# A change to a kernel

A Trainium2 kernel in Tile for eight cores. Each change is traced through the code before it is run; then its result is given, and at the end why.

## The inputs

From the reference program:

~~~python
D_MODEL = 1024
BATCH = 1
SEQ = 256
DEPTH = 2
N_HEADS = 8
KV_HEADS = 2
GROUP = N_HEADS // KV_HEADS
HEAD_DIM = 64
Q_DIM = N_HEADS * HEAD_DIM
KV_DIM = KV_HEADS * HEAD_DIM
WINDOW = 128
BLOCK = 128
NUM_BUCKETS = 32
MAX_DISTANCE = 128
CONV_DIM = 512
CONV_WIDTH = 31
N_BRANCHES = 2
GATE_DIM = N_BRANCHES * D_MODEL
IN_DIM = Q_DIM + 2 * KV_DIM + 2 * CONV_DIM + GATE_DIM
D_FF = 2816
PLE_DIM = 256
NEG_INF = -1e9
kernel_name = "hybrid_gated_swa_conformer_encoder"
_drawn_inputs = setup_float32
def setup_float32(seed: int = 0) -> dict:
    key = jax.random.key(0)
    ks = jax.random.split(key, 26)
    f32 = jnp.float32
    def w(k, shape, fan_in):
        return jax.random.normal(k, shape, f32) * (fan_in ** -0.5)
    def gain(k, shape):
        return 1.0 + 0.02 * jax.random.normal(k, shape, f32)
    L, D = DEPTH, D_MODEL
    return {
        "x": jax.random.normal(ks[0], (BATCH, SEQ, D), f32),
        "p": jax.random.normal(ks[1], (DEPTH, BATCH, SEQ, PLE_DIM), f32),
        "rel_bias": 0.1 * jax.random.normal(ks[2], (NUM_BUCKETS, N_HEADS), f32),
        "norm_ffn1": gain(ks[3], (L, D)),
        "w_ffn1_in": w(ks[4], (L, D, 2 * D_FF), D),
        "w_ffn1_out": w(ks[5], (L, D_FF, D), D_FF),
        "norm_mix": gain(ks[6], (L, D)),
        "w_in": w(ks[7], (L, D, IN_DIM), D),
        "q_norm": gain(ks[8], (L, HEAD_DIM)),
        "k_norm": gain(ks[9], (L, HEAD_DIM)),
        "sink": 0.5 * jax.random.normal(ks[10], (L, N_HEADS), f32),
        "conv_w": w(ks[11], (L, CONV_WIDTH, CONV_DIM), CONV_WIDTH),
        "conv_b": 0.02 * jax.random.normal(ks[12], (L, CONV_DIM), f32),
        "conv_ln_g": gain(ks[13], (L, CONV_DIM)),
        "conv_ln_b": 0.02 * jax.random.normal(ks[14], (L, CONV_DIM), f32),
        "w_attn_out": w(ks[15], (L, Q_DIM, D), Q_DIM),
        "w_conv_out": w(ks[16], (L, CONV_DIM, D), CONV_DIM),
        "w_o": w(ks[17], (L, D, D), D),
        "norm_ffn2": gain(ks[18], (L, D)),
        "w_ffn2_in": w(ks[19], (L, D, 2 * D_FF), D),
        "w_ffn2_out": w(ks[20], (L, D_FF, D), D_FF),
        "norm_pe": gain(ks[21], (L, D)),
        "w_pe_gate": w(ks[22], (L, D, D), D),
        "w_pe_proj": w(ks[23], (L, PLE_DIM, D), PLE_DIM),
    }
def setup_float32(seed=0):
    import zlib
    import numpy as np
    out = dict(_drawn_inputs(seed))
    spreads = {}
    factors = {'rel_bias': 8.0,
     'norm_ffn1': 5.686,
     'norm_mix': 6.101,
     'q_norm': 8.0,
     'k_norm': 8.0,
     'sink': 8.0,
     'conv_b': 14.215,
     'conv_ln_g': 18.909,
     'conv_ln_b': 24.563,
     'norm_ffn2': 6.232,
     'norm_pe': 64.0}
    for name, (base, spread) in spreads.items():
        noise = np.random.default_rng([zlib.crc32(name.encode()), seed]).standard_normal(out[name].shape)
        drawn = base * np.exp(spread * noise) if base else spread * noise
        out[name] = __import__('jax').numpy.asarray(drawn.astype(out[name].dtype))
    for name, factor in factors.items():
        out[name] = (out[name] * factor).astype(out[name].dtype)
    return out
def setup_inputs():
    return {k: jnp.asarray(v).astype(jnp.bfloat16) for k, v in setup_float32(0).items()}
~~~

## The kernel

This version passes the check below. Parts that the changes do not touch are left out, as marked.

~~~python
import math
from concourse import bass, mybir
from concourse.masks import make_identity
F32 = mybir.dt.float32
BF = mybir.dt.bfloat16
H16 = mybir.dt.float16
ACTF = mybir.ActivationFunctionType
OP = mybir.AluOpType
AX = mybir.AxisListType
G = [list(range(8))]
AXES = ("core_a", "core_b", "hbm")
NEG = -1.0e9
L = 2
D = 1024
FF = 352
NH = 2
T = 256 // NH
C = T // 8
C2, K1, K0 = 0.37550057, -3.33447552, 4.99758791
MAGIC = 0x5F375A86
def input_shard_spec():
    return {
        "w_ffn1_out": (None, AXES, None),
        "w_ffn2_out": (None, AXES, None),
        "conv_w": (None, None, AXES),
        "conv_b": (None, AXES),
        "rel_bias": (None, AXES),
        "sink": (None, AXES),
    }
def bucket_ranges():
    large = [(8, 8, 11), (9, 12, 15), (10, 16, 22), (11, 23, 31), (12, 32, 45),
             (13, 46, 63), (14, 64, 90), (15, 91, 128)]
    res = []
    for n in range(8):
        res.append((n, -n, -n))
        if n:
            res.append((16 + n, n, n))
    for b, lo, hi in large:
        res.append((b, -hi, -lo))
        res.append((16 + b, lo, hi))
    return res
def kernel(tc, ins, outs):
    nc = tc.nc
    out = outs[0]
    with (
# ... lines 46 to 50 left out
        tc.tile_pool(name="dr", bufs=1, space=bass.MemoryType.DRAM) as dp,
        tc.manual_schedule(engines={mybir.EngineType.PE, mybir.EngineType.Activation, mybir.EngineType.DVE,
                                    mybir.EngineType.SP, mybir.EngineType.Pool}),
    ):
        def load(dst, src, eng=None):
            return (eng or nc.sync).dma_start(out=dst, in_=src)
        def big(name):
            return pp.tile([128, 512], F32, name=name, tag="big", bufs=3)
        def wide(name, dt=F32, w=512):
            return pp.tile([128, w], dt, name=name, tag="fo", bufs=2)
        def small(name, w=256):
            return pp.tile([128, 512], F32, name=name, tag="sm", bufs=2)[:, 0:w]
        def tpt(name, w, dt=H16):
            return pp.tile([128, w], dt, name=name, tag="tp", bufs=1)
        xt = cp.tile([128, 2, D], BF, name="xt")
        for j in range(2):
            load(xt[:, j, :], ins["x"][0, j * 128:(j + 1) * 128, :], nc.scalar)
        grow = cp.tile([80, 128], BF, name="grow")
# ... lines 69 to 71 left out
        def ld_g(i, eng):
            load(grow[goff[i]:goff[i + 1], :], gsrc[i], eng)
# ... lines 74 to 77 left out
        wz = cp.tile([128, 256], BF, name="wz")
        nc.vector.memset(wz[:], 0.0)
        def warm(n):
            t = pp.tile([128, 512], F32, name="warm", tag="tp", bufs=1)
            for i in range(n):
                nc.tensor.matmul(t[:, 0:256], wz[:, 0:128], wz[:], start=True, stop=True)
        warm(12)
        ident = cp.tile([128, 128], BF, name="ident")
        make_identity(nc, ident[:])
        flip = cp.tile([128, 128], BF, name="flip")
# ... lines 88 to 90 left out
        RX = []
        def bufs(nm, shape, dt=H16, n=NH):
            return [ap_.tile(shape, dt, name=f"{nm}{h}", tag=f"{nm}{h}") for h in range(n)]
# ... lines 94 to 100 left out
        fin = ap_.tile([64, 8, D], BF, name="fin")
# ... lines 102 to 108 left out
        def sem(t):
            return left.pop()
        W = {}
        PIECES = {}
        def w_cols(name, key, layer, pieces, width):
            t = wp.tile([128, 8, width], BF, name=f"{name}{layer}", tag=name, bufs=1)
# ... lines 115 to 126 left out
        def w_rows(name, key, layer, kt, nk=1):
            t = wp.tile([128, kt, D], BF, name=f"{name}{layer}", tag=name, bufs=1)
            src = ins[key][layer]
            full = src.shape[0] // 128
            lst = []
            for k in range(0, full, nk):
                n = min(nk, full - k)
                lst.append((t[:, k:k + n, :], src[k * 128:(k + n) * 128, :].rearrange("(k p) f -> p k f", p=128)))
            if full < kt:
                rem = src.shape[0] - full * 128
                lst.append((t[0:rem, full, :], src[full * 128:, :]))
            W[name, layer], PIECES[name, layer] = t, lst
        def declare(name, l):
            if name in ("f1i", "f2i"):
                w_cols(name, f"w_ffn{name[1]}_in", l, [(pid * FF, FF), (pid * FF + 2816, FF)], 2 * FF)
            elif name == "win":
                w_cols("win", "w_in", l, [(pid * 64, 64), (kv * 64 + 512, 64), (pid * 64 + 768, 64),
                                          (kv * 64 + 640, 64), (pid * 64 + 1280, 64), (pid * 256 + 1792, 256)], 576)
            else:
                key, kt = dict(f1o=("w_ffn1_out", 3), f2o=("w_ffn2_out", 3), wao=("w_attn_out", 4), wco=("w_conv_out", 4),
                               wo=("w_o", 8), wpp=("w_pe_proj", 2), wpg=("w_pe_gate", 8))[name]
                w_rows(name, key, l, kt)
        stream = [(name, l) for l in range(L) for name in ("f1i", "f1o", "win", "wao", "wco", "wo", "f2i", "wpp", "f2o", "wpg")]
        rest = []
        def fetch(n, gate=None):
            for i in range(n):
                if not rest:
                    declare(*stream[0])
                    rest.extend(PIECES[stream.pop(0)])
                d = load(*rest.pop(0))
                if i == 0 and gate is not None:
                    tc.add_manual_dep(
                        d.ins, gate.ins.name,
                        mybir.DependencyInfo(mybir.DependencyClass.Sync, mybir.DependencyReason.DATA),
                        reason="weights queue behind the exchange")
        fetch(8 + 3)
        xo = cp.tile([32, D], BF, name="xo")
        for h in range(NH):
            load(xo[h * C:(h + 1) * C, :], ins["x"][0, bass.ds(pid * C + h * T, C), :])
        rb = cp.tile([33, 1], BF, name="rb")
# ... lines 167 to 170 left out
        bidx = cp.tile([33, 512], BF, name="bidx")
# ... lines 172 to 174 left out
        prow = cp.tile([33, 1], F32, name="prow")
        nc.gpsimd.iota(prow[:], pattern=[[0, 1]], base=0, channel_multiplier=1, allow_small_or_imprecise_dtypes=True)
        hot = cp.tile([33, 512], BF, name="hot")
        nc.gpsimd.tensor_scalar(hot[:], bidx[:], prow[:, 0:1], None, OP.is_equal)
        crow = cp.tile([36, 128], BF, name="crow")
# ... lines 180 to 188 left out
        sinkb = cp.tile([128, L], BF, name="sinkb")
        load(sinkb[:], ins["sink"].rearrange("l o -> o l").to_broadcast([128, L]), nc.gpsimd)
        fetch(7)
        po = cp.tile([32, L, 256], BF, name="po")
# ... lines 193 to 195 left out
        def const(name, v, w=1, dt=F32):
            t = cp.tile([128, w], dt, name=name)
            nc.vector.memset(t[:], v)
            return t
# ... lines 200 to 206 left out
        ident_f = cp.tile([128, 128], F32, name="ident_f")
        nc.vector.tensor_copy(ident_f[:], ident[:])
        ident_q = cp.tile([128, 128], F32, name="ident_q")
        nc.vector.tensor_scalar_mul(ident_q[:], ident[:], 0.25)
        ident16 = cp.tile([128, 128], H16, name="ident16")
        nc.vector.tensor_copy(ident16[:], ident[:])
        i2 = cp.tile([128, 128], BF, name="i2")
# ... lines 214 to 216 left out
        xT = [ap_.tile([128, 8, 8, C], H16, name=f"xT_{h}") for h in range(NH)]
        tps, rs0 = [], []
        ss = cp.tile([128, 2], F32, name="ss")
        ones_f = const("ones_f", 1.0, 128)
        for h in range(NH):
# ... lines 222 to 225 left out
            if h == 0:
                gps0 = tpt("gps0", 96, BF)
                nc.tensor.transpose(gps0[:, 0:16], grow[0:16, :], ident[0:16, 0:16])
                g0 = cp.tile([128, 16], F32, name="g0")
                nc.vector.tensor_scalar_mul(g0[:], gps0[:, 0:16], C2 / 8.0)
            sq = tp.tile([128, D], BF, name="sq0", tag="snd", bufs=2)
            nc.scalar.activation(sq[:], xt[:, h, :], ACTF.Square, scale=1.0 / 32.0, accum_out=ss[:, h:h + 1])
        def x_gain(h):
            v = tps[h][:].rearrange("p (k r c) -> p k r c", k=8, c=C)
            for q in range(2):
                nc.vector.tensor_tensor(
                    xT[h][:, :, 4 * q:4 * q + 4, :].rearrange("p r k c -> p k r c"), v[:, 4 * q:4 * q + 4],
                    g0[:, 4 * q:4 * q + 4].unsqueeze(2).unsqueeze(3).to_broadcast([128, 4, 8, C]), OP.mult)
        toep = cp.tile([128, 384], BF, name="toep")
        def bias_strip(hot):
            sps = tpt("sps", 512, F32)
            nc.tensor.matmul(sps[0:1, :], rb[:], hot[:], start=True, stop=True)
            strip = cp.tile([1, 512], BF, name="strip")
            nc.scalar.copy(strip[:], sps[0:1, :])
            sdr = dp.tile([1, 512], BF, name="sdr")
            load(sdr[:], strip[:], nc.gpsimd)
            return lambda: load(toep[:], bass.AP(sdr[:].tensor, sdr[:].offset, [[1, 128], [1, 384]]), nc.gpsimd)
        def x_rows():
            x, r = (tp.tile([128, 2], F32, name=nm, bufs=1) for nm in ("msx", "rsx"))
            nc.vector.tensor_scalar_add(x[:], ss[:], 1e-6)
            for step in rsqrt_steps(r[:], x[:], 2, 1, "rx", 1):
                step()
            dg = []
            for h in range(NH):
                d = tp.tile([128, 128], F32, name=f"rdg{h}", bufs=1)
                nc.vector.tensor_scalar_mul(d[:], ident_f[:], r[:, h:h + 1])
                dg.append(d)
            return dg
        def x_scale(dg):
            ps = small("rsp")
            for h in range(NH):
                nc.tensor.matmul(ps[:, h * T:(h + 1) * T], ones_f[:], dg[h][:], start=True, stop=True)
            for h in range(NH):
                r = tp.tile([128, 8, C], F32, name=f"rs0_{h}", bufs=1)
                nc.scalar.copy(r[:].rearrange("p r c -> p (r c)"), ps[:, h * T:(h + 1) * T])
                rs0.append(r)
        I32 = mybir.dt.int32
        def rsqrt_steps(out_, x, n, shift, nm, b=2):
            y, m, a, t = (tp.tile([128, n], F32, name=f"{nm}_{i}", bufs=b) for i in "ymat")
            return [
                lambda: nc.vector.tensor_scalar(y[:].bitcast(I32), x.bitcast(I32), -0.5, float(MAGIC + (shift << 23)), OP.mult, OP.add),
                lambda: nc.vector.tensor_tensor(m[:], y[:], y[:], OP.mult),
                lambda: nc.vector.scalar_tensor_tensor(a[:], m[:], 0.25 ** shift, x, OP.mult, OP.mult),
                lambda: nc.vector.scalar_tensor_tensor(t[:], a[:], K1, a[:], OP.add, OP.mult),
                lambda: nc.vector.scalar_tensor_tensor(out_, t[:], K0, y[:], OP.add, OP.mult)]
        def rsqrt_to(out_, x, n, shift, nm, b=2, between={}):
            for i, step in enumerate(rsqrt_steps(out_, x, n, shift, nm, b)):
                if i in between:
                    between[i]()
                op = step()
            return op
        res = [None] * NH
        def xchg(cc, dst_tile, dst, src, sem, pat):
            kw = dict(repeat="R p f -> S p R f") if pat == "ag" else dict(rearrange="R p S f -> S p R f")
            inc = cc.remote_dma_broadcast_einops(dst, src, remote_sem=sem, **kw)
            cc.wait_inc(sem, inc, acquire=[dst_tile[:]])
        class Ffn:
            def __init__(self, l, which, h, u, rs):
                self.wi, self.wo = W[f"f{which}i", l], W[f"f{which}o", l]
                self.u, self.rs, self.ps, self.gu, self.b = u, rs, {}, {}, {}
                self.hid = tp.tile([128, 3, T], H16, name="hid")
            def mm(self, m, parts=(0, 1), ks=range(8), tile=None):
                rows = 128 if m < 2 else 96
                if m not in self.ps:
                    self.ps[m] = (tile or big)("gu")
                for s in parts:
                    for k in ks:
                        nc.tensor.matmul(self.ps[m][0:rows, s * T:(s + 1) * T],
                                         self.wi[:, k, s * FF + m * 128:s * FF + m * 128 + rows],
                                         self.u[:, :, k, :], start=(k == 0 and s == 0), stop=(k == 7 and s == 1))
            def scale(self, m):
                rows = 128 if m < 2 else 96
                gu = tp.tile([128, 2, T], H16, name="gu")
                nc.vector.tensor_tensor(
                    gu[0:rows].rearrange("p s (r c) -> p s r c", c=C),
                    self.ps[m][0:rows, 0:2 * T].rearrange("p (s r c) -> p s r c", s=2, c=C),
                    self.rs[0:rows].unsqueeze(1).to_broadcast([rows, 2, 8, C]), OP.mult)
                th = tp.tile([128, T], H16, name="th")
                nc.scalar.activation(th[0:rows], gu[0:rows, 0, :], ACTF.Tanh, scale=2.0)
                b = tp.tile([128, T], H16, name="fb")
                nc.vector.tensor_tensor(b[0:rows], gu[0:rows, 0, :], gu[0:rows, 1, :], OP.mult)
                self.gu[m], self.b[m] = th, b
            def hidden(self, m):
                rows = 128 if m < 2 else 96
                nc.vector.scalar_tensor_tensor(self.hid[0:rows, m, :], self.gu[m][0:rows], 1.0, self.b[m][0:rows],
                                               OP.add, OP.mult)
            def out(self, m, tile=None):
                rows = 128 if m < 2 else 96
                if m == 0:
                    self.po = [(tile or wide)("fo") for _ in range(2)]
                for d in range(8):
                    nc.tensor.matmul(self.po[d // 4][:, (d % 4) * T:(d % 4 + 1) * T],
                                     self.wo[0:rows, m, d * 128:(d + 1) * 128], self.hid[0:rows, m, :],
                                     start=(m == 0 and d % 4 == 0), stop=(m == 2 and d % 4 == 3))
            def send(self, cc, sem, recv):
                snd = tp.tile([128, 8, 8, C], H16, name="snd", tag="snd", bufs=2)
                for q in range(2):
                    dst = snd[:, :, 4 * q:4 * q + 4, :].rearrange("p s e c -> p e s c")
                    src = self.po[q][:].rearrange("p (e s c) -> p e s c", e=4, c=C)
                    if q == 0:
                        nc.vector.tensor_copy(dst, src)
                    else:
                        op = nc.scalar.copy(dst, src)
                xchg(cc, recv, recv[:], snd[:].rearrange("p s k c -> p s (k c)"), sem, "a2a")
                return op
        def new_res(h):
            return ap_.tile([128, 8, C], F32, name=f"res{h}", tag=f"res{h}", bufs=2)
        def keep_res(h, hp, scale):
            r = new_res(h)
            nc.vector.tensor_scalar_mul(r[:], hp, scale)
            res[h] = r
        def reduce_start(h):
            ps = small("red")
            nc.tensor.matmul(ps[:, 0:T], ident_q[:], res[h][:].rearrange("p k c -> p (k c)"), start=True, stop=False)
            return ps
        def reduce_mm(ps, recv):
            for s in range(8):
                nc.tensor.matmul(ps[:, 0:T], ident[:], recv[:, s, :], start=False, stop=(s == 7))
            return ps[:, 0:T].rearrange("p (k c) -> p k c", c=C)
        done = {}
        def scaled(hp, g):
            hg = tp.tile([128, 8, C], H16, name="hg")
            done["hg"] = nc.vector.tensor_tensor(hg[:], hp, g.unsqueeze(2).to_broadcast([128, 8, C]), OP.mult)
            return hg
        def send_u(cc, hg, u, sem):
            xchg(cc, u, u[:].rearrange("p r k c -> p r (k c)"), hg[:].rearrange("p k c -> p (k c)"), sem, "ag")
        def squares(hp, scale):
            sq = tp.tile([128, 8, C], BF, name="sq")
            nc.scalar.activation(sq[:], hp, ACTF.Square, scale=scale)
            return sq
        def stat_mm(sql):
            ps = small("ms")
            for i, sq in enumerate(sql):
                for k in range(8):
                    done["ms"] = nc.tensor.matmul(ps[:, i * C:(i + 1) * C], ones_d[:], sq[:, k, :], start=(k == 0), stop=(k == 7))
            return ps
        def stat_ms(ps):
            st = tp.tile([128, 1, C], F32, name="stm")
            return st, nc.vector.tensor_scalar_add(st[:, 0, :], ps[:, 0:C], 1e-6)
        def stat(ps, n, shift):
            st = tp.tile([128, 2, n], F32, name="st")
            nc.vector.tensor_scalar_add(st[:, 1, :], ps[:, 0:n], 1e-6)
            op = rsqrt_to(st[:, 0, :], st[:, 1, :], n, shift, "rq")
            return st, op
        def stat_steps(ps, n, shift):
            st = tp.tile([128, 2, n], F32, name="st")
            return st, [lambda: nc.vector.tensor_scalar_add(st[:, 1, :], ps[:, 0:n], 1e-6)] + rsqrt_steps(
                st[:, 0, :], st[:, 1, :], n, shift, "rq")
        def send_s(cc, st, sbuf, sem):
            xchg(cc, sbuf, sbuf[:].rearrange("p r s c -> p r (s c)"), st[:, 0:1, :].rearrange("p s c -> p (s c)"), sem, "ag")
        def hview(ap):
            return ap.rearrange("p (h r c) -> p h r c", h=NH, c=C)
        def sview(snd, slot):
            return snd[:, :, slot, :].rearrange("p r (h c) -> p h r c", h=NH)
        class Mix:
            def __init__(self, l, u, s2):
                self.l, self.u, self.s2 = l, u, s2
                self.win = W["win", l]
                self.qk, self.vg, self.gp = big("qk"), big("vg"), big("gp")
                self.spec = dict(qk=(self.qk, 0, 0, 128), gat=(self.vg, 256, 256, 64), vv=(self.vg, 0, 128, 128),
                                 g0=(self.gp, 0, 320, 128), g1=(self.gp, 256, 448, 128))
                self.rsj = tp.tile([128, 256], F32, name="rsj", bufs=1)
                self.msb = tp.tile([128, 256], BF, name="msb", bufs=1)
                self.snd = tp.tile([128, 8, 4, 32], H16, name="msnd", bufs=1)
                def t(nm, n, dt=H16):
                    return tp.tile([n, 256], dt, name=nm, bufs=1)
                self.sq, self.rs, self.gaz, self.vvs = t("qsq", 128, BF), t("qrs", 128, F32), t("gaz", 64), t("vvs", 128)
                self.qk0 = tp.tile([128, T], F32, name="qk0", bufs=1)
                self.gac, self.gsg = t("gac", 64), t("gsg", 64)
                self.kn, self.qn, self.gz = t("kn", 64), t("qn", 64), [t(f"gz{i}", 128) for i in range(2)]
            def proj(self, which, h):
                ps, o, lo, n = self.spec[which]
                for k in range(8):
                    nc.tensor.matmul(ps[0:n, o + h * T:o + (h + 1) * T], self.win[:, k, lo:lo + n], self.u[h][:, :, k, :],
                                     start=(k == 0), stop=(k == 7))
            def mean_squares(self, h):
                nc.vector.tensor_copy(self.msb[:, h * T:(h + 1) * T].rearrange("p (r c) -> p r c", c=C), self.s2[h][:, :, 0, :])
            def scales(self, h):
                src = self.s2[h][:, :, 0, :]
                sl = slice(h * T, (h + 1) * T)
                lg = tp.tile([128, T], F32, name="lgj")
                nc.scalar.activation(lg[:].rearrange("p (r c) -> p r c", c=C), src, ACTF.Ln)
                nc.scalar.activation(self.rsj[:, sl], lg[:], ACTF.Exp, scale=-0.5, bias=lns[:])
            def bias(self):
                self.sc = [wide(f"s{j}") for j in range(2)]
                for j in range(2):
                    nc.tensor.matmul(self.sc[j][:, 256:257], ident[:], sinkb[:, self.l:self.l + 1], start=True, stop=True)
                    nc.tensor.matmul(self.sc[j][:, 0:256], flip[:], toep[:, 128:384] if j == 0 else toep[:, 0:256],
                                     start=True, stop=False)
            def keep_qk(self):
                nc.vector.tensor_copy(self.qk0[:], self.qk[:, 0:T])
            def square(self, h):
                sl = slice(h * T, (h + 1) * T)
                nc.scalar.activation(self.sq[:, sl], self.qk0[:] if h == 0 else self.qk[:, sl], ACTF.Square)
            def norm_mm(self, h):
                sl = slice(h * T, (h + 1) * T)
                self.nps = tpt("qms", 512, F32)
                nc.tensor.matmul(self.nps[:, 0:T], epsm[:], self.msb[:, sl], start=True, stop=False)
                nc.tensor.matmul(self.nps[:, 0:T], bd[:], self.sq[:, sl], start=False, stop=True)
            def norm_and_glu(self, h):
                sl = slice(h * T, (h + 1) * T)
                lg = tp.tile([128, T], F32, name="lg", bufs=1)
                nc.scalar.activation(lg[:], self.nps[:, 0:T], ACTF.Ln)
                e = tp.tile([64, T], F32, name="se")
                nc.scalar.activation(e[:], self.gac[:, sl], ACTF.Exp, scale=-1.0)
                nc.scalar.activation(self.rs[:, sl], lg[:], ACTF.Exp, scale=-0.5)
                ln = tp.tile([64, T], F32, name="sl")
                nc.scalar.activation(ln[:], e[:], ACTF.Ln, bias=1.0)
                nc.scalar.activation(self.gsg[:, sl], ln[:], ACTF.Exp, scale=-1.0)
            def glu_logits(self, h):
                sl = slice(h * T, (h + 1) * T)
                self.row_scaled(self.gaz, self.vg[:, 256:512], h)
                nc.vector.tensor_scalar_max(self.gac[:, sl], self.gaz[:, sl], -80.0)
            def glu(self, h):
                sl = slice(h * T, (h + 1) * T)
                o = 15 + h * T
                cpad = cpads[self.l]
                nc.vector.tensor_tensor(cpad[0:64, o:o + T], self.vvs[0:64, sl], self.gsg[:, sl], OP.mult)
                nc.vector.tensor_copy(cpad[64:128, o - 1:o + T - 1], cpad[0:64, o:o + T])
            def row_scaled(self, out_, ps, h):
                sl = slice(h * T, (h + 1) * T)
                n = out_.shape[0]
                nc.vector.tensor_tensor(out_[0:n, sl], ps[0:n, sl], self.rsj[0:n, sl], OP.mult)
            def values(self, h):
                self.row_scaled(self.vvs, self.vg[:, 0:256], h)
            def heads(self, h):
                sl = slice(h * T, (h + 1) * T)
                src = self.qk0[:] if h == 0 else self.qk[:, sl]
                for t, p0 in ((self.kn, 64), (self.qn, 0)):
                    nc.vector.scalar_tensor_tensor(t[:, sl], src[p0:p0 + 64, :], qkg[p0:p0 + 64, self.l:self.l + 1],
                                                   self.rs[p0:p0 + 64, sl], OP.mult, OP.mult)
            def finish(self, cc, sem, recv):
                l, snd, proj, sc, vvs = self.l, self.snd, self.proj, self.sc, self.vvs
                proj("qk", 1)
                self.square(1)
                self.scales(1)
                proj("gat", 1)
                self.norm_mm(1)
                proj("g1", 0)
                self.glu_logits(1)
                self.norm_and_glu(1)
                proj("vv", 1)
                self.heads(1)
                self.values(1)
                proj("g0", 1)
                for j in range(2):
                    nc.tensor.matmul(sc[j][:, 0:256], self.qn[:, j * 128:(j + 1) * 128], self.kn[:], start=False, stop=True)
                self.glu(1)
                vps = tpt("vps", 128)
                for j in range(2):
                    nc.tensor.transpose(vps[:, j * 64:(j + 1) * 64], vvs[64:128, j * 128:(j + 1) * 128], ident16[64:128, 64:128])
                mxs = [tp.tile([128, 3], F32, name="mx") for j in range(2)]
                pes, pns = [], []
                for j in range(2):
                    nc.vector.tensor_reduce(mxs[j][:, 0:1], sc[j][:, 0:257], AX.X, OP.max, negate=True)
                for j in range(2):
                    pe = tp.tile([128, 257], H16, name="pe")
                    nc.scalar.activation(pe[:], sc[j][:, 0:257], ACTF.Exp, bias=mxs[j][:, 0:1], accum_out=mxs[j][:, 1:2])
                    pes.append(pe)
                nc.scalar.preload_act_table_set("exp_and_others")
                cv = small("cv")
                def conv(js):
                    for j in js:
                        nc.tensor.matmul(cv[:], cw[l][:, j, :], cpads[l][:, 2 * j:2 * j + 256], start=(j == 0), stop=(j == 15))
                conv(range(0, 8))
                proj("g1", 1)
                vs = tp.tile([128, 2, 2, 64], H16, name="vs", bufs=1)
                nc.vector.tensor_copy(vs[:], vps[:].rearrange("p (a b) -> p a b", a=2).unsqueeze(2).to_broadcast([128, 2, 2, 64]))
                pT_ = tp.tile([128, 2, 256], H16, name="pT_", bufs=1)
                for j in range(2):
                    mx = mxs[j]
                    nc.vector.reciprocal(mx[:, 2:3], mx[:, 1:2])
                    pn = tp.tile([128, 256], H16, name="pn")
                    nc.vector.tensor_scalar_mul(pn[:], pes[j][:, 0:256], mx[:, 2:3])
                    pns.append(pn)
                for i in range(2):
                    nc.vector.tensor_tensor(self.gz[i][:], self.gp[:, 256 * i:256 * i + 256], self.rsj[:], OP.mult)
                    nc.scalar.activation(sview(snd, 2 + i), hview(self.gz[i][:]), ACTF.Tanh, scale=0.5)
                if l == 0:
                    conv_taps(0, range(14, 16), nc.vector)
                conv(range(8, 11))
                tps = tpt("ptp", 512)
                for j in range(2):
                    for kj in range(2):
                        o = kj * 256 + j * 128
                        nc.tensor.transpose(tps[:, o:o + 128], pns[j][:, kj * 128:(kj + 1) * 128], ident16[:])
                nc.vector.tensor_copy(pT_[:], tps[:].rearrange("p (a b) -> p a b", a=2))
                conv(range(11, 16))
                ops = small("ops")
                for kj in range(2):
                    nc.tensor.matmul(ops[:], vs[:, kj, :, :].rearrange("p a b -> p (a b)"), pT_[:, kj, :],
                                     start=(kj == 0), stop=(kj == 1))
                nc.scalar.activation(sview(snd, 1), hview(cv[:]), ACTF.Identity, bias=cT[:, 32 + l:33 + l])
                op = nc.vector.tensor_copy(sview(snd, 0), hview(ops[:]))
                xchg(cc, recv, recv[:].rearrange("p r s c -> p r (s c)"), snd[:].rearrange("p r s c -> p r (s c)"), sem, "a2a")
                return op
        def mix_out(l, rv):
            warm(10)
            sq = tp.tile([128, 8, 32], H16, name="csq", bufs=1)
            nc.scalar.activation(sq[:], rv[:, :, 1, :], ACTF.Square, scale=0.25)
            st = small("cst")
            for s in range(8):
# ... lines 533 to 536 left out
            om = tp.tile([128, 4, 32], H16, name="om", bufs=1)
# ... lines 538 to 544 left out
            mean = tp.tile([128, 32], F32, name="mean", bufs=1)
            m2 = tp.tile([128, 32], F32, name="m2", bufs=1)
            nc.vector.tensor_copy(mean[:], st[:, 0:32])
            nc.vector.tensor_tensor(m2[:], st[:, 0:32], mean[:], OP.mult)
            m2e = tp.tile([128, 32], F32, name="m2e", bufs=1)
            nc.vector.tensor_scalar_add(m2e[:], m2[:], -1e-5)
            var = tp.tile([128, 32], F32, name="var", bufs=1)
            nc.vector.scalar_tensor_tensor(var[:], st2[:, 0:32], 16.0, m2e[:], OP.mult, OP.subtract)
            rs = tp.tile([128, 32], F32, name="crs", bufs=1)
            dd = tp.tile([128, 4, 32], F32, name="dd", bufs=1)
            dg = tp.tile([128, 4, 32], F32, name="dg", bufs=1)
            for e in range(2):
                p0, p1 = 64 * e, 64 * e + 64
                nc.gpsimd.tensor_tensor(dd[p0:p1], rv[p0:p1, e:8:2, 1, :],
                                        mean[p0:p1, :].unsqueeze(1).to_broadcast([64, 4, 32]), OP.subtract)
            nc.gpsimd.tensor_tensor(dg[:], dd[:], gT[:, 64 + 4 * l:68 + 4 * l].unsqueeze(2).to_broadcast([128, 4, 32]), OP.mult)
            def gv(ap):
                return ap.rearrange("p (s e c) -> p s e c", e=2, c=32)
            m1 = tp.tile([128, 8, 32], H16, name="m1", bufs=1)
            def gate_attn(q):
                nc.vector.scalar_tensor_tensor(
                    m1[:, 4 * q:4 * q + 4, :].rearrange("p (s e) c -> p s e c", e=2), rv[:, 2 * q:2 * q + 2, 2:4, :], 1.0,
                    gv(ya[:, 128 * q:128 * q + 128]), OP.add, OP.mult)
            rsqrt_to(rs[:], var[:], 32, 0, "rc", 1, {3: lambda: gate_attn(0), 4: lambda: gate_attn(1)})
            z = tp.tile([128, 4, 32], F32, name="z", bufs=1)
            nc.vector.tensor_tensor(z[:], dg[:], rs[:].unsqueeze(1).to_broadcast([128, 4, 32]), OP.mult)
            zb = tp.tile([128, 4, 32], F32, name="zb", bufs=1)
            nc.vector.tensor_tensor(zb[:], z[:], gT[:, 72 + 4 * l:76 + 4 * l].unsqueeze(2).to_broadcast([128, 4, 32]), OP.add)
            sg = tp.tile([128, 4, 32], F32, name="zs", bufs=1)
            nc.scalar.activation(sg[:], zb[:], ACTF.Tanh, scale=2.0)
            cs = tp.tile([128, 4, 32], H16, name="cs", bufs=1)
            nc.vector.scalar_tensor_tensor(cs[:], sg[:], 1.0, zb[:], OP.add, OP.mult)
            ps = small("hps")
            for h in range(NH):
                nc.tensor.matmul(ps[:].rearrange("p (k c) -> p k c", c=32)[:, :, h * C:(h + 1) * C], ident_f[:], res[h][:],
                                 start=(h == 0), stop=False)
            def wo_mm(x, ks, last):
                for k in ks:
                    for d in range(8):
                        nc.tensor.matmul(ps[:, d * 32:(d + 1) * 32], W["wo", l][:, k, d * 128:(d + 1) * 128], x[:, k, :],
                                         start=False, stop=(last and k == 7 and d == 7))
            wo_mm(m1, range(8), False)
            warm(2)
            yc = [wide("yc") for q in range(2)]
            m2c = tp.tile([128, 8, 32], H16, name="m2c", bufs=1)
# ... lines 590 to 593 left out
            for q in range(2):
                nc.vector.scalar_tensor_tensor(
                    m2c[:, 4 * q:4 * q + 4, :].rearrange("p (s e) c -> p s e c", e=2), rv[:, 4 + 2 * q:6 + 2 * q, 2:4, :], 1.0,
                    gv(yc[q][:, 0:128]), OP.add, OP.mult)
                wo_mm(m2c, range(4 * q, 4 * q + 4), q == 1)
            hv = ps[:].rearrange("p (k c) -> p k c", c=32)
            return [hv[:, :, h * C:(h + 1) * C] for h in range(NH)]
        def pe_proj(l):
            ps = wide("prj")
            for d in range(8):
                for k in range(2):
                    nc.tensor.matmul(ps[:, d * 32:(d + 1) * 32], W["wpp", l][:, k, d * 128:(d + 1) * 128], pT[:, l, k, :],
                                     start=(k == 0), stop=(k == 1))
            t = cp.tile([128, 8, 32], F32, name=f"proj{l}")
            nc.scalar.mul(t[:].rearrange("p k c -> p (k c)"), ps[:, 0:256], 0.5)
            return t
        def pe_mm(l, hg, ps=None, ds=range(8)):
            ps = ps or big("zps")
            for d in ds:
                for k in range(8):
                    nc.tensor.matmul(ps[:, d * C:(d + 1) * C], W["wpg", l][:, k, d * 128:(d + 1) * 128], hg[:, k, :],
                                     start=(k == 0), stop=(k == 7))
            return ps
        def pe_gate(l, ps, st):
            z = tp.tile([128, 8, C], F32, name="pz")
            nc.vector.tensor_tensor(z[:], ps[:, 0:T].rearrange("p (k c) -> p k c", c=C),
                                    st[:, 0, :].unsqueeze(1).to_broadcast([128, 8, C]), OP.mult)
            sg = tp.tile([128, 8, C], F32, name="pe_s")
            nc.scalar.activation(sg[:], z[:], ACTF.Tanh, scale=0.5)
            return sg
        def pe_add(sg, p, base, out_):
            q = tp.tile([128, 8, C], F32, name="pq")
            nc.vector.scalar_tensor_tensor(q[:], sg[:], 1.0, p, OP.add, OP.mult)
            return nc.vector.tensor_tensor(out_, q[:], base, OP.add)
        gT = cp.tile([128, 80], F32, name="gT")
        def gain(norm, l):
            return gT[:, 16 * norm + 8 * l:16 * norm + 8 * l + 8]
        u = xT
        for l in range(L):
# ... lines 633 to 636 left out
            if True:
                if l == 0:
                    fa = Ffn(l, 1, 0, u[0], None)
                    fb = Ffn(l, 1, 1, u[1], None)
                    x_gain(0)
                    dg = x_rows()
# ... lines 643 to 657 left out
                    cT = cp.tile([128, 36], F32, name="cT")
                    cw = [cp.tile([128, 16, 128], BF, name=f"cw{ll}") for ll in range(L)]
                    def conv_taps(ll, js, eng):
                        for j in js:
                            c = 15 * ll + j if j < 15 else 30 + ll
                            eng.tensor_scalar_mul(cw[ll][:, j, :], i2[:], cT[:, c:c + 1])
                    fa.out(0, tile=lambda n: small(n, 512))
                    fa.out(1)
                    xps = pp.tile([128, 1024], BF, name="xps", tag="big", bufs=3)
                    for k in range(8):
                        nc.tensor.transpose(xps[:, k * 32:(k + 1) * 32], xo[:, k * 128:(k + 1) * 128], ident[0:32, 0:32])
                    for h in range(NH):
                        r = new_res(h)
                        nc.scalar.copy(r[:], xps[:, 0:256].rearrange("p (k c) -> p k c", c=32)[:, :, h * C:(h + 1) * C])
                        res[h] = r
                    gps = pp.tile([128, 1024], BF, name="gps", tag="big", bufs=3)
# ... lines 674 to 679 left out
                    fb.scale(0)
                    gate = fa.send(cc, sem(r1[0]), r1[0])
                    load_toep()
                    fetch(2, gate)
                    fb.scale(1)
                    fb.hidden(0)
# ... lines 686 to 690 left out
                    qkg = cp.tile([128, L], F32, name="qkg")
                    nc.vector.tensor_copy(qkg[:], cT[:, 34:36])
                    nc.vector.tensor_scalar_mul(qkg[0:64, :], cT[0:64, 34:36], 0.125)
                    conv_taps(0, range(3), nc.vector)
                else:
                    fb.mm(0, parts=(0,))
                    fa.out(0)
                    fb.mm(0, parts=(1,))
                    fa.out(1)
                    fa.out(2)
                    gate = fa.send(cc, sem(r1[0]), r1[0])
                    fetch(2, gate)
                    fb.scale(0)
                    fb.mm(1)
# ... lines 705 to 712 left out
                if l:
# ... lines 714 to 716 left out
                    fb.hidden(1)
                    st, gate = stat_ms(pm)
                fb.hidden(2)
                keep_res(0, pr, 4.0)
                fb.out(0)
                fb.out(1)
                if not l:
                    pm = stat_mm([sqa])
                fb.out(2)
                if not l:
                    st, gate = stat_ms(pm)
                send_s(cc, st, s2[0], sem(s2[0]))
                fetch(1, done["ms"])
                gate = fb.send(cc, sem(r1[1]), r1[1])
                nc.scalar.preload_act_table_set("natural_log_exp_and_others")
                fetch(2, gate)
                prb = reduce_start(1)
                if l == 0:
                    pps = tpt("pps", 128, BF)
                    for ll in range(L):
                        for k in range(2):
                            o = (2 * ll + k) * 32
                            nc.tensor.transpose(pps[:, o:o + 32], po[:, ll, k * 128:(k + 1) * 128], ident[0:32, 0:32])
                    pT = cp.tile([128, L, 2, 32], BF, name="pT")
                    nc.vector.tensor_copy(pT[:].rearrange("p l k c -> p (l k c)"), pps[:])
                    conv_taps(0, range(3, 10), nc.vector)
                mx = Mix(l, u2, s2)
                mx.proj("qk", 0)
                mx.keep_qk()
                if l == 0:
                    conv_taps(0, range(10, 14), nc.vector)
                mx.square(0)
                mx.proj("gat", 0)
                mx.mean_squares(0)
                mx.scales(0)
                prb = reduce_mm(prb, r1[1])
                mx.proj("vv", 0)
                hg = scaled(prb, gain(1, l))
                send_u(cc, hg, u2[1], sem(u2[1]))
                sqb = squares(prb, 4.0)
                mx.norm_mm(0)
                mx.glu_logits(0)
                mx.norm_and_glu(0)
                mx.proj("g0", 0)
                pm = stat_mm([sqb])
                mx.bias()
                mx.values(0)
                st, _ = stat_ms(pm)
                send_s(cc, st, s2[1], sem(s2[1]))
                mx.heads(0)
                keep_res(1, prb, 4.0)
                mx.mean_squares(1)
                mx.glu(0)
                fetch(10, done["ms"])
                gate = mx.finish(cc, sem(rm), rm)
                fetch(12, gate)
                if not last:
                    conv_taps(1, range(8), nc.vector)
                hps = mix_out(l, rm)
                for h in range(NH):
                    hg = scaled(hps[h], gain(2, l))
                    send_u(cc, hg, u3[h], sem(u3[h]))
                sql = [squares(hps[h], 1.0) for h in range(NH)]
                fetch(1, done["hg"])
                warm(7)
                pm = stat_mm(sql)
                prj = pe_proj(l)
                st, gate = stat(pm, 2 * C, 1)
                send_s(cc, st, s3, sem(s3))
                fetch(6, gate)
                for h in range(NH):
                    keep_res(h, hps[h], 1.0)
                if not last:
                    prg = tp.tile([128, 8, 32], F32, name="prg", bufs=1)
                    nc.vector.tensor_tensor(prg[:], prj[:], gain(0, l + 1).unsqueeze(2).to_broadcast([128, 8, 32]), OP.mult)
                    conv_taps(1, range(8, 16), nc.gpsimd)
                warm(2)
            if True:
                fa = Ffn(l, 2, 0, u3[0], s3[:, :, 0, 0:C])
# ... lines 796 to 805 left out
                fb.mm(0, parts=(1,))
                gate = fa.send(cc, sem(r2[0]), r2[0])
                fetch(4 if last else 7, gate)
                fb.scale(0)
                fb.mm(1)
# ... lines 811 to 824 left out
                pm = stat_mm([sqa])
                gate = fb.send(cc, sem(r2[1]), r2[1])
                if not last:
                    fetch(4, gate)
                st, _ = stat(pm, C, 6)
                def prescale(h):
                    if last:
                        return None
                    t = tp.tile([128, 8, C], F32, name="rg")
                    nc.vector.tensor_tensor(t[:], res[h][:], gain(0, l + 1).unsqueeze(2).to_broadcast([128, 8, C]), OP.mult)
                    return t
                def fin_add(h, sg):
                    o = tp.tile([128, 8, C], BF, name="fin")
                    pe_add(sg, prj[:, :, h * C:(h + 1) * C], res[h][:], o[:])
                    return o
                def fin_send(h, o, copies):
                    p0, p1 = 32 * h, 32 * h + C
                    fs = tp.tile([128, D], BF, name="fsn", tag="snd", bufs=2)
                    for q in range(2):
                        fps = wide("fps", BF, 512)
                        for k in range(4):
                            nc.tensor.transpose(fps[p0:p1, k * 128:(k + 1) * 128], o[:, 4 * q + k, :], ident[:])
                        op = copies[q](fs[p0:p1, q * 512:(q + 1) * 512], fps[p0:p1, :])
                    inc = cc.remote_dma_broadcast_einops(fin[p0:p1], fs[p0:p1], remote_sem=fin_sems[h], repeat="R p f -> S p R f")
                    cc.wait_inc(fin_sems[h], inc, acquire=[fin[p0:p1]])
                    return op
                def next_send(h, sg, rg):
                    hg = tp.tile([128, 8, C], H16, name="hg")
                    done["hg"] = pe_add(sg, prg[:, :, h * C:(h + 1) * C], rg[:], hg[:])
                    send_u(cc, hg, u4[h], sem(u4[h]))
                def next_res(h, sg):
                    r = new_res(h)
                    pe_add(sg, prj[:, :, h * C:(h + 1) * C], res[h][:], r[:])
                    res[h] = r
                    return squares(r[:], 1.0)
                prb = reduce_start(1)
                zp = pe_mm(l, hga)
                rga = prescale(0)
                warm(3)
                sga = pe_gate(l, zp, st)
                if not last:
                    next_send(0, sga, rga)
                    fetch(3, done["hg"])
                prb = reduce_mm(prb, r2[1])
                hgb = scaled(prb, gain(3, l))
                sqb = squares(prb, 4.0)
                if last:
                    o = fin_add(0, sga)
                    warm(5)
                    zp = pe_mm(l, hgb, None, range(4))
                    pmb = stat_mm([sqb])
                    pe_mm(l, hgb, zp, range(4, 8))
                    stb, steps = stat_steps(pmb, C, 6)
                    for step in steps:
                        step()
                    fin_send(0, o, (nc.scalar.copy, nc.scalar.copy))
                    sgb = pe_gate(l, zp, stb)
                    keep_res(1, prb, 4.0)
                    warm(16)
                    o = fin_add(1, sgb)
                    last_op = fin_send(1, o, (nc.vector.tensor_copy, nc.scalar.copy))
                else:
                    sq = next_res(0, sga)
                    warm(6)
                    zp = pe_mm(l, hgb, None, range(4))
                    pm = stat_mm([sq, sqb])
                    pe_mm(l, hgb, zp, range(4, 8))
                    x = tp.tile([128, 2 * C], F32, name="stx", bufs=1)
                    stb = tp.tile([128, 1, 2 * C], F32, name="stb", bufs=1)
                    nc.vector.tensor_scalar(x[:, 0:C], pm[:, 0:C], 1e-6, 1024.0, OP.add, OP.mult)
                    nc.vector.tensor_scalar_add(x[:, C:2 * C], pm[:, C:2 * C], 1e-6)
                    steps = rsqrt_steps(stb[:, 0, :], x[:], 2 * C, 6, "rb", 1)
                    steps[0]()
                    keep_res(1, prb, 4.0)
                    steps[1]()
                    steps[2]()
                    steps[3]()
                    gate = steps[4]()
                    rgb = prescale(1)
                    send_s(cc, stb[:, :, 0:C], s4[0], sem(s4[0]))
                    sgb = pe_gate(l, zp, stb[:, :, C:2 * C])
                    next_send(1, sgb, rgb)
                    fetch(4, done["hg"])
                    sq = next_res(1, sgb)
                    warm(3)
                    fa = Ffn(l + 1, 1, 0, u4[0], s4[0][:, :, 0, :])
                    fa.mm(0)
                    fa.mm(1)
                    pm = stat_mm([sq])
                    fa.mm(2)
                    st, b_ = stat_steps(pm, C, 1)
                    fa.scale(0)
                    b_[0]()
# ... lines 918 to 923 left out
                    b_[4]()
                    gate = b_[5]()
                    fa.hidden(1)
                    fa.hidden(2)
                    send_s(cc, st, s4[1], sem(s4[1]))
                    fetch(2, gate)
                    fb = Ffn(l + 1, 1, 1, u4[1], s4[1][:, :, 0, :])
        everything.__exit__(None, None, None)
        for h in range(NH):
            d = nc.sync.dma_start(out=out[0, h * T:(h + 1) * T, :].rearrange("(r p) f -> p r f", p=C), in_=fin[32 * h:32 * h + C])
            if h == 0:
                tc.add_manual_dep(d.ins, last_op.ins.name,
# ... lines 936 to 938 left out
~~~

## The check

Each version is built for the chip and then run in the instruction-level simulator with its race detector on. The run must end, and the outputs must be finite and agree with the reference within bounds. A version can fail by a data race, a semaphore race, a deadlock, NaN or inf, wrong values, a read of memory that it has not written, or a refusal by the build. The simulator fills memory that was never written with NaN and refuses most reads of bytes that still belong to an earlier tile. Tile gives a tile its slot at its first write; tiles of one tag take their slots in the order in which the code first writes them, while other ready work may be reordered; a deadlock over slots is found when the kernel is built.

## Change 1, to the kernel above

~~~diff
--- before.py
+++ after.py
@@ -469,6 +469,7 @@
                 proj("g1", 0)
                 self.glu_logits(1)
                 self.norm_and_glu(1)
+                nc.scalar.preload_act_table_set("exp_and_others")
                 proj("vv", 1)
                 self.heads(1)
                 self.values(1)
@@ -487,35 +488,35 @@
                     pe = tp.tile([128, 257], H16, name="pe")
                     nc.scalar.activation(pe[:], sc[j][:, 0:257], ACTF.Exp, bias=mxs[j][:, 0:1], accum_out=mxs[j][:, 1:2])
                     pes.append(pe)
-                nc.scalar.preload_act_table_set("exp_and_others")
+                proj("g1", 1)
                 cv = small("cv")
                 def conv(js):
                     for j in js:
                         nc.tensor.matmul(cv[:], cw[l][:, j, :], cpads[l][:, 2 * j:2 * j + 256], start=(j == 0), stop=(j == 15))
-                conv(range(0, 8))
-                proj("g1", 1)
-                vs = tp.tile([128, 2, 2, 64], H16, name="vs", bufs=1)
-                nc.vector.tensor_copy(vs[:], vps[:].rearrange("p (a b) -> p a b", a=2).unsqueeze(2).to_broadcast([128, 2, 2, 64]))
-                pT_ = tp.tile([128, 2, 256], H16, name="pT_", bufs=1)
+                def gate(i):
+                    nc.vector.tensor_tensor(self.gz[i][:], self.gp[:, 256 * i:256 * i + 256], self.rsj[:], OP.mult)
+                    nc.scalar.activation(sview(snd, 2 + i), hview(self.gz[i][:]), ACTF.Tanh, scale=0.5)
+                conv(range(0, 13))
+                gate(0)
+                if l == 0:
+                    conv_taps(0, range(14, 16), nc.vector)
                 for j in range(2):
                     mx = mxs[j]
                     nc.vector.reciprocal(mx[:, 2:3], mx[:, 1:2])
                     pn = tp.tile([128, 256], H16, name="pn")
                     nc.vector.tensor_scalar_mul(pn[:], pes[j][:, 0:256], mx[:, 2:3])
                     pns.append(pn)
-                for i in range(2):
-                    nc.vector.tensor_tensor(self.gz[i][:], self.gp[:, 256 * i:256 * i + 256], self.rsj[:], OP.mult)
-                    nc.scalar.activation(sview(snd, 2 + i), hview(self.gz[i][:]), ACTF.Tanh, scale=0.5)
-                if l == 0:
-                    conv_taps(0, range(14, 16), nc.vector)
-                conv(range(8, 11))
+                gate(1)
+                vs = tp.tile([128, 2, 2, 64], H16, name="vs", bufs=1)
+                nc.vector.tensor_copy(vs[:], vps[:].rearrange("p (a b) -> p a b", a=2).unsqueeze(2).to_broadcast([128, 2, 2, 64]))
+                pT_ = tp.tile([128, 2, 256], H16, name="pT_", bufs=1)
                 tps = tpt("ptp", 512)
                 for j in range(2):
                     for kj in range(2):
                         o = kj * 256 + j * 128
                         nc.tensor.transpose(tps[:, o:o + 128], pns[j][:, kj * 128:(kj + 1) * 128], ident16[:])
                 nc.vector.tensor_copy(pT_[:], tps[:].rearrange("p (a b) -> p a b", a=2))
-                conv(range(11, 16))
+                conv(range(13, 16))
                 ops = small("ops")
                 for kj in range(2):
                     nc.tensor.matmul(ops[:], vs[:, kj, :, :].rearrange("p a b -> p (a b)"), pT_[:, kj, :],
@@ -767,9 +768,9 @@
                 keep_res(1, prb, 4.0)
                 mx.mean_squares(1)
                 mx.glu(0)
-                fetch(10, done["ms"])
+                fetch(9 if l else 10, done["ms"])
                 gate = mx.finish(cc, sem(rm), rm)
-                fetch(12, gate)
+                fetch(11 if l else 12, gate)
                 if not last:
                     conv_taps(1, range(8), nc.vector)
                 hps = mix_out(l, rm)
@@ -837,7 +838,7 @@
                     o = tp.tile([128, 8, C], BF, name="fin")
                     pe_add(sg, prj[:, :, h * C:(h + 1) * C], res[h][:], o[:])
                     return o
-                def fin_send(h, o, copies):
+                def fin_send(h, o, copies, between=None):
                     p0, p1 = 32 * h, 32 * h + C
                     fs = tp.tile([128, D], BF, name="fsn", tag="snd", bufs=2)
                     for q in range(2):
@@ -845,6 +846,8 @@
                         for k in range(4):
                             nc.tensor.transpose(fps[p0:p1, k * 128:(k + 1) * 128], o[:, 4 * q + k, :], ident[:])
                         op = copies[q](fs[p0:p1, q * 512:(q + 1) * 512], fps[p0:p1, :])
+                        if between and q == 0:
+                            between()
                     inc = cc.remote_dma_broadcast_einops(fin[p0:p1], fs[p0:p1], remote_sem=fin_sems[h], repeat="R p f -> S p R f")
                     cc.wait_inc(fin_sems[h], inc, acquire=[fin[p0:p1]])
                     return op
@@ -877,10 +880,11 @@
                     stb, steps = stat_steps(pmb, C, 6)
                     for step in steps:
                         step()
-                    fin_send(0, o, (nc.scalar.copy, nc.scalar.copy))
-                    sgb = pe_gate(l, zp, stb)
+                    gates = []
+                    fin_send(0, o, (nc.scalar.copy, nc.scalar.copy), lambda: gates.append(pe_gate(l, zp, stb)))
+                    sgb, = gates
                     keep_res(1, prb, 4.0)
-                    warm(16)
+                    warm(9)
                     o = fin_add(1, sgb)
                     last_op = fin_send(1, o, (nc.vector.tensor_copy, nc.scalar.copy))
                 else:
@@ -902,6 +906,7 @@
                     gate = steps[4]()
                     rgb = prescale(1)
                     send_s(cc, stb[:, :, 0:C], s4[0], sem(s4[0]))
+                    fetch(1, gate)
                     sgb = pe_gate(l, zp, stb[:, :, C:2 * C])
                     next_send(1, sgb, rgb)
                     fetch(4, done["hg"])
~~~

### Trace

1. The hunks, in order.
 - `finish`, first hunk: a `preload_act_table_set("exp_and_others")` moves ahead of `proj("vv", 1)`. It touches the ACT queue only.
 - `finish`, second hunk: `proj("g1", 1)` goes before `cv`. The conv splits become 0-12 and 13-15. A local `gate(i)` covers the two gate pairs, and the `vs` copy moves below them. It touches `gp`, `cv` (tag sm), `vps`/`ptp` (tag tp), `gz`, `snd` and `cw[0]`.
 - Fetch counts around `finish`: 10 becomes 9 and 12 becomes 11 when `l` is 1.
 - `fin_send`: a `between` hook after the first copy, used for `pe_gate` at the last layer. `warm(16)` becomes `warm(9)`.
 - The `else` branch: a new `fetch(1, gate)` after `send_s(cc, stb...)`.

2. Preload. Does any ACT op between the new place and the old one need Ln? `norm_and_glu(1)`, which holds the last Ln calls of `finish`, is issued before it. `heads`, `values` and `glu` use `nc.vector` only. The next ACT op is `ACTF.Exp` into `pe`, then `Tanh`. The Trainium skill lists exp and tanh together in `exp_and_others`, so the loaded set serves both.

3. Conv taps. `conv(range(0, 13))` reads `cw[l][:, 0..12, :]`. For l = 0 the writers are `conv_taps(0, range(3))`, `range(3, 10)` and `range(10, 14)`, all issued earlier on DVE. Taps 14 and 15 are written by `conv_taps(0, range(14, 16), nc.vector)`, which stands before `conv(range(13, 16))`. For l = 1, `range(8)` and `range(8, 16)` were written during layer 0. The flags follow j: `start` at 0 and `stop` at 15, on the same `cv`. The largest index at j = 15 still reads up to column 286, as it did before. Every tap has its writer first.

4. `gp`. `gate(0)` reads columns 0:256, whose writers are `proj("g0", 0)` and `proj("g0", 1)`. `gate(1)` reads 256:512, from `proj("g1", 0)` and the moved `proj("g1", 1)`. All four precede the reads in the code. Does the `start=True` of g1 clear a sum still open in that bank? The g0 h = 1 group stopped at its k = 7 before `glu(1)`, so only finished sums lie there. The DVE reads follow the PE writes by the tile dependencies, and PE's next work goes to `cv`, a different bank.

5. Slots. Tag `tp` has one slot, so `ptp` needs `vps` released, and the `vs` copy is the last reader of `vps`. On DVE that copy now stands after `gate(1)`, still ahead of the transposes into `ptp`. Can DVE be stuck before it? `gate(0)` and `gate(1)` wait on PE projections already queued, and `reciprocal` waits on the ACT `Exp`. `Exp` waits on the `tensor_reduce` issued before. ACT's `Tanh` waits on the DVE multiply just above it. PE's `conv(0..12)` waits on `glu(1)` and earlier taps only. No arrow points to later work, so there is no cycle here. `cv` and then `ops` are the next tiles of tag `sm`, in the old order.

6. Name check. Inside `finish`, `gate` is a local function. The caller's `gate = mx.finish(...)` takes the returned `op`, which is still the `tensor_copy` into `sview(snd, 0)`. The local name shadows the caller's `gate` inside `finish`, which never reads the caller's.

7. `fin_send` hook. The lambda reads `zp` after `pe_mm(l, hgb, zp, range(4, 8))`, and `stb` after all six steps. `fps` has tag `fo` with two slots; the hook allocates only SBUF tiles `pz` and `pe_s`. The list gets exactly one entry because the test is `q == 0`, so `sgb, = gates` unpacks. ACT runs copy, Tanh, copy; the Tanh waits on the DVE multiply, which waits on PE work already queued. `warm(9)` writes and reads only scratch.

8. Fetch counts. How many pieces are there, and do the calls still cover them? `w_rows` gives one piece per 128 rows: f1o 352 rows gives 2 + 1 = 3, wao 4, wco 4, wo 8, wpp 2, f2o 3, wpg 8, in all 32 per layer. `w_cols` is partly left out; `fetch(8 + 3)` and then `fetch(7)` fit 8 pieces for f1i and 7 for win, giving 32 + 8 + 8 + 7 = 55 per layer, 110 in all.
 - Old printed calls: 11 + 7 = 18 at the start. Layer 0: 2 + 1 + 2 + 10 + 12 + 1 + 6 + 7 + 4 + 3 + 4 + 2 = 54. Layer 1: 2 + 1 + 2 + 10 + 12 + 1 + 6 + 4 = 38. Sum 110, an exact match, which confirms the guess of 8 and 7.
 - The total was necessarily exact: one more would index the empty `stream[0]`, and one fewer would leave out the last piece.

9. New total. Layer 1 loses 1 at `fetch(9 if l else 10, ...)` and 1 at `fetch(11 if l else 12)`. The new `fetch(1, gate)` sits in the `else` of `if last`, which runs once, for l = 0. Net: 110 - 2 + 1 = 109. Running values: 66 before the new fetch (55 + 8 + 3, so it takes win's first piece), 67 after it, 71, 73 at the end of layer 0. Layer 1: 75, 76, 78, then 87 after 9, 98 after 11, 99 after `fetch(1, done["hg"])`, 105 after `fetch(6, gate)`, 109 after `fetch(4 if last else 7, gate)`. The following `if not last: fetch(4, gate)` does not run, and the later fetches lie in the non-last branch.

10. Which weights are affected? Within layer 1 the boundaries are f1i 63, f1o 66, win 73, wao 77, wco 81, wo 89, f2i 97, wpp 99, f2o 102, wpg 110. `pe_proj` comes after count 99, so wpp is complete; wo at 89 is complete by 98. The missing one is piece 110, `t[:, 7:8, :]` of `wpg1`.

11. Is that piece read? For l = 1, `pe_mm(l, hga)` runs `for k in range(8)` with `W["wpg", l][:, k, d * 128:(d + 1) * 128]`, so at d = 0, k = 7 it loads `wpg1[:, 7, 0:128]`. The tile exists, since pieces 0 to 6 were written. Its tag is `wpg` with `bufs=1`, so the slot is the one that held `wpg0`, whose k = 7 part was written in layer 0. Nothing writes that part under `wpg1`. Could a left-out line load it? The old total would then exceed the pieces, or the old calls would not need to sum to exactly 110; a left-out fetch cannot fit the exact count.

12. Forecast. The reordered `finish` and the `fin_send` hook close on their waits. The fault that is certain on every schedule is the fetch budget, one short in layer 1. The first matmul with k = 7 of layer 1's first `pe_mm` reads 128 weight columns of `wpg1` never loaded, bytes left by `wpg0`. The simulator should refuse this read before any value reaches an output, so the failure is expected as a read of memory that still holds another tile's data.

Verdict before the run: it reads memory that it has not written, or goes out of bounds (chance of passing: 4 in 100).

### Result

The version read memory that it had not written, or went out of bounds.

~~~text
concourse.bass_interp.WorkerFailure: Worker process crashed during simulation: 1 (exit code 1), 2 (exit code 1), 3 (exit code 1), 4 (exit code 1), 5 (exit code 1), 6 (exit code 1), 7 (exit code 1), 8 (exit code 1)
Worker 1 raised RuntimeError: Attempt to read data for sbuf tensor wpg1_2648 (id: 330) accessed memory that's potentially conflicting with
- wpg0_1252 (line 128, id: 168)
(The other workers' errors are in this exception's `raised`, and on stderr.)
~~~

## Trying a fix

Step 11 found this: wpg1 reads bytes last held by wpg0, because step 9's total is 109 of 110 pieces. The new fetch(1, gate) pays back one decrement, so the second, fetch(11 if l else 12, gate), is the slip; a repair must fetch 12 there again.

~~~diff
--- before.py
+++ after.py
@@ -771,5 +771,5 @@
                 fetch(9 if l else 10, done["ms"])
                 gate = mx.finish(cc, sem(rm), rm)
-                fetch(11 if l else 12, gate)
+                fetch(12, gate)
                 if not last:
                     conv_taps(1, range(8), nc.vector)
~~~

Layer 1 now counts 73, 75, 76, 78, 87, 99, 100, 106, 110, so piece 110 of wpg1 is loaded before layer 1's first pe_mm, and from 87 on the totals are those of the kernel before the change. The early piece is number 67, win's first, whose old tile has had its last reader. A fault hidden in the reordered finish or in the fin_send hook stays possible, but the trace found none. Chance of passing: 92 in 100.

The patched version passed the check.

The run confirms that `fetch(12, gate)` cures the missing load; no chip was run. It gives up only the layer 1 decrement after `finish`; the moved preload, the reordered gates, the hook and the early `fetch(1, gate)` stay, none proven alone. Restoring `fetch(10, done["ms"])` for both layers instead would also give 110, so the words "a repair must fetch 12 there again" are too strong: either of the two decrements could be taken back. Calling the early piece "number 67, win's first" rests on the left-out `w_cols` lines.

## Why change 1 failed

The rule, from the stated check: for most reads, a tile's bytes may be read only after they have been written under that tile, not while they belong to an earlier one in the slot. Here `fetch` takes pieces strictly in order, so only an exact total protected the end of the last weight. A chip would be harmed (not run): layer 1's gate would use layer 0's rows for `k` = 7.

The trace in hindsight. The forecast was right; steps 9 to 11 decided it.

Step 11 is circular: "a left-out fetch cannot fit the exact count" leans on step 8's 8 and 7 pieces, a guess because `w_cols` is partly left out. Step 8 is wrong to say that the sum "confirms the guess", since it counts printed calls only. The firm ground is that the passing total must be exact, wherever its calls stand, and that the change nets -1. The runs settle the tile and its missing load; the boundaries inside layer 1 before `wpg` remain inferred.

Step 5 is false in "waits on `glu(1)` and earlier taps only". `cv` has tag `sm` with `bufs=2`, so its first matmul also waits for a slot that `red` or `ms` held, last read by `keep_res(1, prb, 4.0)` and `stat_ms(pm)`. Those reads are issued earlier, so no cycle follows, and the patched version built and ran. In step 3, 286 is the end of the slice; the last column read is 285.

To carry over. When a change redistributes counted prefetch calls over a fixed stream, add up all the calls over every layer and branch and compare with the total before the change: a net loss leaves the last pieces unloaded, and a single-slot tag then exposes the previous layer's tile.
